# A change to a kernel

A Trainium2 kernel in raw Bass. Each change is traced through the code before it is run; then its result is given, and at the end why.

## The inputs

From the reference program:

~~~python
D_MODEL = 1024
BATCH = 1
SEQ = 1024
DEPTH = 2
N_MIXERS = 2
PLE_DIM = 256
CONV_DIM = D_MODEL
CONV_WIDTH = 31
HEAD_DIM = 64
HEADS_PER_GROUP = 8
DILATION_GROUPS = ((128, 1), (512, 4), (2048, 16))
N_GROUPS = len(DILATION_GROUPS)
QKV_DIM = N_GROUPS * HEADS_PER_GROUP * HEAD_DIM
ATTN_OUT_DIM = HEADS_PER_GROUP * HEAD_DIM
BLOCK = 128
ROPE_THETA = 500000.0
ROT_DIM = HEAD_DIM // 4
EPS = 1e-6
NEG_INF = -1e30
N_CONV_LAYERS = (DEPTH + 1) // 2
N_ATTN_LAYERS = DEPTH // 2
OUT_SCALE = (2.0 * DEPTH) ** -0.5
PLE_SCALE = 0.5
DEPTH_2 = 1
GRID_W = 64
NA_HEADS = 8
NA_HEAD_DIM = 64
NA_WIDTH = NA_HEADS * NA_HEAD_DIM
NA_ROWS = 8
NA_COLS = 16
RET_HEADS = 4
RET_QK_DIM = 64
RET_V_DIM = 2 * RET_QK_DIM
RET_QK_WIDTH = RET_HEADS * RET_QK_DIM
RET_V_WIDTH = RET_HEADS * RET_V_DIM
RET_CHUNK = 128
ROPE_BASE = 10000.0
MIX_WIDTH = NA_WIDTH + RET_V_WIDTH
IN_WIDTH = 3 * NA_WIDTH + 2 * RET_QK_WIDTH + 2 * RET_V_WIDTH
D_FF = 4 * D_MODEL
NEG = -1e30
F32 = jnp.float32
def setup_inputs(seed=0):
    out = dict(first_inputs(seed))
    for name, value in second_inputs(seed + 1).items():
        if name != "x":
            out[name + "_2"] = value
    return out
def setup_inputs(seed=0):
    import zlib
    import numpy as np
    out = dict(_drawn_inputs(seed))
    spreads = {}
    factors = {'norm_g': 8.0,
     'conv_dw_b': 6.37,
     'conv_ln_g': 8.0,
     'conv_ln_b': 8.0,
     'attn_q_norm': 8.0,
     'attn_k_norm': 8.0,
     'ple_norm_g': 64.0,
     'na_rpb_2': 200.0,
     'ret_norm_gain_2': 51.17,
     'norm_mix_2': 10.303,
     'norm_mlp_2': 51.744,
     'norm_final_2': 19.182}
    for name, (base, spread) in spreads.items():
        noise = np.random.default_rng([zlib.crc32(name.encode()), seed]).standard_normal(out[name].shape)
        drawn = base * np.exp(spread * noise) if base else spread * noise
        out[name] = __import__('jax').numpy.asarray(drawn.astype(out[name].dtype))
    for name, factor in factors.items():
        out[name] = (out[name] * factor).astype(out[name].dtype)
    return out
~~~

## The kernel

This version passes the check below. Parts that the changes do not touch are left out, as marked.

~~~python
from collections import defaultdict
from contextlib import ExitStack, contextmanager
import concourse.bass as bass
from concourse import mybir
F32 = mybir.dt.float32
F32R = mybir.dt.float32r
I32 = mybir.dt.int32
ALU = mybir.AluOpType
ACT = mybir.ActivationFunctionType
AX = mybir.AxisListType
P = 128
D = 1024
T = 1024
KT = D // P
HALF = 512
PLE_K = 2
# ... lines 17 to 22 stand in the diff
GRID_W = 64
NA_ROWS = 8
RET_HEADS = 4
FF_CHUNKS = 4
EPS = 1e-6
NEG = -1e30
SCALE = HD**-0.5
ROUND = 12582912.0
PI = 3.1415925
INV_TWO_PI = 0.15915494309189535
# ... lines 33 to 36 left out
POOL_TAPS = 11
# ... lines 38 to 40 left out
W_TILES = {"conv_in": 24, "conv_out": 8, "ple0": 8, "attn": PAIRS * 10, "attn_out": 4, "ple1": 8,
           "na": PAIRS * 3, "ret": 12, "mix_out": 8, "mlp": 64}
# ... lines 43 to 57 left out
class Tally:
# ... lines 59 to 63 left out
    def now(self, name, back=0):
        at = self.base[name] - back
        for i, per in self.loops:
            at = i * per.get(name, 0) + at
        return at
    def next(self, name, n=1):
        self.base[name] += n
        return self.now(name)
    @contextmanager
    def loop(self, eng, count, **per):
        start = dict(self.base)
        with eng.Fori(0, count) as i:
            self.loops.append((i, per))
            yield i
            self.loops.pop()
        found = {k: v - start.get(k, 0) for k, v in self.base.items() if v != start.get(k, 0)}
        assert found == per, f"one pass raises {found}"
        for k, v in per.items():
            self.base[k] = start.get(k, 0) + count * v
class Region:
    def __init__(self, nc, *spans):
        self.nc, self.spans = nc, [list(s) for s in spans]
    def take(self, name, shape, dt=F32):
        n = 4
        for x in shape[1:]:
            n *= x
        for span in self.spans:
            if span[1] - span[0] >= n:
                at = span[0]
                span[0] += -(-n // 32) * 32
                self.at = at
                return self.nc.alloc_sbuf_tensor_at(name, shape, dt, offset=at)
        raise ValueError(f"no room for {name}")
def build(nc, x, p, positions, vecs, dw, w, wp, rpb, decay, masks, na_masks, rot, mats, diffs, stats_dram, out,
          stop=99):
    with ExitStack() as ctx:
# ... lines 100 to 104 left out
        S = Semaphores()
# ... lines 106 to 108 left out
        KB = 1024
        X0, HA0, HB0, W0, M0 = base, base + 32 * KB, base + 96 * KB, base + 160 * KB, base + 184 * KB
# ... lines 111 to 124 left out
        ones = rm.take("ones", [P, P])
        ident = rm.take("ident", [P, P])
        head_ones = rm.take("head_ones", [P, P])
        perm = rm.take("perm", [P, P])
# ... lines 129 to 135 left out
        def col(name, k=0, n=1):
            return vec[:, VEC[name] + k:VEC[name] + k + n]
        def dcol(name, k):
            return vec[:, bass.ds(k + VEC[name], 1)]
        rc = Region(nc, (X0, HA0))
# ... lines 141 to 149 left out
        ry = Region(nc, (HB0, W0))
        Y = ry.take("Y", [P, KT, T])
        G = ry.take("G", [P, KT, T])
        def side(tag, at):
            a = Region(nc, (at + 28 * KB, at + 32 * KB)).take(f"p_{tag}0", [P, T])
            b = Region(nc, (at + 60 * KB, at + 64 * KB)).take(f"p_{tag}1", [P, T])
            return a, b
        ra = Region(nc, (HB0, W0), (free0, end))
        y_at = ra.take("y_at", [P, PAIRS, T])
        qT, kT, vT, q_in, k_in, cosT, sinT = (
# ... lines 160 to 165 stand in the diff
        st_x = ra.take("st_x", [P, GROUPS, GROUPS, BLOCKS, 2, 2])
        cw = ra.take("cw", [P, 3, GROUPS * GROUPS * BLOCKS * 2])
        q_root = ra.take("q_root", [P, T])
        at_q = Region(nc, (ra.at, ra.at + 4 * KB))
        sc = [at_q.take(f"sc{i}", [P, 2, 2 * P]) for i in range(2)]
# ... lines 171 to 177 stand in the diff
        mix = rmix.take("mix", [P, KT, T])
        nqT, nkT, nvT = (rmix.take(n, [P, T]) for n in ("nqT", "nkT", "nvT"))
        nV = rmix.take("nV", [P, BLOCKS, P])
        na_mask = rmix.take("na_mask", [P, NA_ALL + NA_INNER, GRID_W])
        bias = [rmix.take(f"bias{h}", [P, NA_ALL + NA_INNER, GRID_W]) for h in range(2)]
        nO = rmix.take("nO", [P, BLOCKS, 2, HD])
        NK = 5 * P
# ... lines 185 to 187 left out
        rr = Region(nc, (HA0 + 32 * KB, HB0), (free0, end))
# ... lines 189 to 193 left out
        d_neg = Region(nc, (rr.at, rr.at + 8 * KB)).take("d_neg", [P, SPAN])
# ... lines 195 to 198 left out
        p_a, p_b = side("A", HA0), side("B", HB0)
        AB = [ctx.enter_context(nc.psum_tensor(f"ps_{n}", [P, T], F32)) for n in "AB"]
        CD = [ctx.enter_context(nc.psum_tensor(f"ps_{n}", [P, T], F32)) for n in "CD"]
# ... lines 202 to 204 left out
        def attn_keys(g, b):
            own = (b, 1, P if g < 2 else 2 * P)
# ... lines 207 to 214 left out
        def stats_moves(tile, own, g):
            tile = tile.rearrange("p b h s -> p b (h s)")
            d = stats_dram[g]
            if own == 0:
                return [(tile, d.rearrange("(b p) s -> p b s", p=P))]
            if own == 1:
                return [(tile[:, c::2, :], d[c * HALF:(c + 1) * HALF].rearrange("(p r) s -> p r s", r=4))
                        for c in range(2)]
            d = d.rearrange("(i b r) s -> r i b s", b=BLOCKS, r=2)
            return [(tile[c * HD:(c + 1) * HD], d[c]) for c in range(2)]
        @block.sync
        def _(sp):
            n = Tally()
            def weight_pair(t):
                for q in range(2):
                    sp.wait_ge(S[f"w_ready{q}"], n.now(f"w_ready{q}"))
# ... lines 231 to 235 left out
            sp.dma_start(ones[:, :], mats[0]).then_inc(S["ones_loaded"], 16)
# ... lines 237 to 240 left out
            sp.dma_start(ident[:, :], mats[1]).then_inc(S["ident_loaded"], 16)
            sp.dma_start(head_ones[:, :], mats[2]).then_inc(S["head_ones_loaded"], 16)
            sp.dma_start(perm[:, :], mats[3]).then_inc(S["perm_loaded"], 16)
            with n.loop(sp, N_USE // 2 - 1, w_ready0=1, w_ready1=1) as i:
                weight_pair(i * 2 + 2)
            if stop == 2:
# ... lines 247 to 249 left out
                sp.wait_ge(S["stored"], 16 * PAIRS)
# ... lines 251 to 269 left out
        def _(pool):
# ... lines 271 to 273 left out
            def split_lo(q):
                pool.wait_ge(S["w_rounded"], n.next("w_rounded"))
                pool.tensor_tensor(w_lo[q][:, :, :], w_raw[q][:, :, :], w_hi[q][:, :, :].bitcast(F32),
                                   ALU.subtract).then_inc(S[f"w_ready{q}"], 1)
# ... lines 278 to 285 left out
            def add_taps(u, part, first=False):
                for j in range(ADD_ENDS[part], ADD_ENDS[part + 1]):
                    if j == 0:
                        pool.wait_ge(S["tap_product"], n.next("tap_product"))
                        if not first:
                            pool.wait_ge(S["y_ready"], n.now("y_ready"))
                            n.next("y_ready")
                    pool.wait_ge(S["tap_product"], n.next("tap_product"))
                    if j > 0:
                        pool.wait_ge(S["pool_tap"], n.now("pool_tap"))
                    pool.tensor_tensor(accp[u][:, :], (tap_out[0] if j == 0 else accp[u])[:, :],
                                       tap_out[(j + 1) % 2][:, :], ALU.add).then_inc(S["pool_tap"], 1)
# ... lines 298 to 313 left out
            for k in range(KT):
                pool.wait_ge(S["z_hi"], k + 1)
                pool.tensor_tensor(HA[1][:, k, :], Y[:, k, :], HA[0][:, k, :].bitcast(F32),
                                   ALU.subtract).then_inc(S["z_ready"], 1)
# ... lines 318 to 320 left out
            with n.loop(pool, (N_USE - W_TILES["conv_in"]) // 2 - 1, w_loaded0=16, w_loaded1=16, lin_done0=1,
                        lin_done1=1, w_rounded=2):
# ... lines 323 to 325 left out
            for i, k in enumerate(POOL_OUT):
                pool.wait_ge(S["out_gained"], i + 1)
                pool.tensor_tensor(X[:, k, :], X[:, k, :], rstd[:, :], ALU.mult).then_inc(S["pool_out_ready"], 1)
        @block.tensor
        def _(pe):
            n = Tally()
            def take_ab():
                b = n.ab
                n.ab ^= 1
                pe.wait_ge(S[f"ab_free{b}"], n.now(f"ab_free{b}"))
                n.next(f"ab_free{b}")
                return b
            def take_cd():
                b = n.cd
                n.cd ^= 1
                pe.wait_ge(S[f"cd_free{b}"], n.now(f"cd_free{b}"))
                n.next(f"cd_free{b}")
                return b
# ... lines 344 to 362 left out
            def column_sums(src, m, b, first=True, last=True):
                for c in range(2):
                    cols = slice(c * HALF, (c + 1) * HALF)
                    op = pe.matmul(CD[b][:, cols], m[:, :], src[:, cols], start=first, stop=last)
                return op
            def norm_stats():
                pe.wait_ge(S["ssum_added"], n.next("ssum_added", KT))
                column_sums(ssum, ones, take_cd()).then_inc(S["stats_done"], 1)
# ... lines 371 to 391 left out
            for k in range(KT):
                pe.wait_ge(S["y_sq_ready"], k + 1)
                column_sums((sq, ta)[k % 2], ones, b, k == 0, k == KT - 1).then_inc(S["y_sq_used"], 1)
# ... lines 395 to 427 left out
            def scores(u, keys, q, k):
# ... lines 429 to 436 left out
                op.then_inc(S["scores_done"], 1)
# ... lines 438 to 442 left out
            def values(u, b, keys, t, v):
                h, bq = UNITS[u]
                k0, nk = keys(bq)
                pe.wait_ge(S["turned_copied"], n.next("turned_copied"))
# ... lines 447 to 450 left out
            def attention(keys, q, k, v_t, s, t, v):
                slots = {}
                for u in range(len(UNITS) + 2):
# ... lines 454 to 457 left out
                    if 1 <= u <= len(UNITS):
                        pe.wait_ge(S["probs_ready"], n.next("probs_ready"))
# ... lines 460 to 464 left out
            def dilated(g):
                slots = {}
                for u in range(BLOCKS + 2):
                    if u < BLOCKS:
                        k0, nk, _ = attn_keys(g, u)
                        b = take_ab()
                        for h in range(2):
                            rows = slice(HD * h, HD * h + HD)
                            op = pe.matmul(AB[b][:, h * HALF:h * HALF + nk * P], qT[rows, u * P:(u + 1) * P],
                                           kT[rows, k0 * P:(k0 + nk) * P], start=True, stop=True)
                        op.then_inc(S["scores_done"], 1)
                    if u == 1:
                        turn(lambda c: vT[:, c * P:(c + 1) * P], BLOCKS)[1].then_inc(S["v_turned"], 1)
                    if 1 <= u <= BLOCKS:
                        pe.wait_ge(S["probs_ready"], n.next("probs_ready"))
# ... lines 480 to 482 left out
                    if u >= 2:
                        k0, nk, _ = attn_keys(g, u - 2)
                        pe.wait_ge(S["turned_copied"], n.next("turned_copied"))
                        for h in range(2):
                            for c in range(nk):
                                at = (h * nk + c) * P
                                op = pe.matmul(CD[slots[u - 2]][:, T - P + HD * h:T - P + HD * h + HD],
# ... lines 490 to 511 stand in the diff
                b = take_cd()
                for c in range(2):
                    half = CD[b][:, c * HALF:(c + 1) * HALF]
                    todo = [(0, 4 * c + i, half[:, i * P:(i + 1) * P], ident[:, :]) for i in range(4)]
                    todo += [(1, 2 * r + c, half.rearrange("p (t r) -> p r t", r=4)[:, r, :], ident[:, :])
                             for r in range(4)]
                    todo += [(2, r // 2, half.rearrange("p (t r) -> p r t", r=16)[:, r, :],
                              ident[:, (r % 2) * HD + c * 32:(r % 2) * HD + c * 32 + 32]) for r in range(16)]
                    for i, (g, blk, dst, sel) in enumerate(todo):
                        op = pe.matmul(dst, O[:, g, blk, :], sel, start=(i == 0), stop=(i == len(todo) - 1),
                                       skip_group_check=True)
                op.then_inc(S["combined"], 1)
            def pair(last):
                for g in range(GROUPS):
                    if g > 0:
                        qkv(g % 2, g)
                    pe.wait_ge(S["qk_ready"], n.next("qk_ready"))
                    dilated(g)
                linear(1, HA)
                if not last:
                    qkv(0, 0)
                combine()
# ... lines 534 to 541 stand in the diff
            if stop < 3:
                return
            def ys_ready(k):
                pe.wait_ge(S["ys_ready"], k + 1)
            def out_half(t, half, pre=None):
                if half == 0:
                    pe.wait_ge(S[f"w_ready{t}"], n.next(f"w_ready{t}"))
                b = take_ab()
                for k in range(PAIRS):
                    if pre:
                        pre(k)
                    op = products(b, t, YS, [k], w0=half * PAIRS, first=(k == 0), last=(k == PAIRS - 1))
# ... lines 554 to 566 left out
            with n.loop(pe, PAIRS // 2, w_ready0=3, w_ready1=3, ab_free0=19, ab_free1=19, cd_free0=18, cd_free1=18,
                        probs_ready=32, turned_copied=32, nO_scaled=2):
# ... lines 569 to 571 left out
                        .then_inc(S["combined"], 1)
                for t in range(2):
                    linear(t, HB)
                    linear(t ^ 1, HB)
                    if t == 1:
                        turn_out()
# ... lines 578 to 584 stand in the diff
                    pe.wait_ge(S[f"ab_free{b}"], n.now(f"ab_free{b}"))
                bq = linear(0, HB)
                bk = linear(1, HB)
                evacuated(bq)
                column_sums(rqT, perm, take_cd()).then_inc(S["rq_swapped"], 1)
                evacuated(bk)
                column_sums(rkT, perm, take_cd()).then_inc(S["rk_swapped"], 1)
# ... lines 592 to 596 left out
                v_copied = n.now(f"cd_free{turned}")
                pe.wait_ge(S["rqk_ready"], n.next("rqk_ready"))
                for h in range(2):
                    rows = slice(HD * h, HD * h + HD)
                    slots = []
                    for jt in range(BLOCKS + 1):
# ... lines 603 to 610 left out
                        if jt == 1:
                            pe.wait_ge(S[f"cd_free{turned}"], v_copied)
# ... lines 613 to 622 left out
                    pe.wait_ge(S[f"cd_free{out_b}"], n.now(f"cd_free{out_b}"))
                    column_sums(r_m1, ones, take_cd()).then_inc(S["r_sum"], 1)
# ... lines 625 to 631 left out
                    column_sums(r_root, ones, take_cd()).then_inc(S["r_var"], 1)
# ... lines 633 to 659 left out
        def _(act):
# ... lines 661 to 664 left out
            def after(name):
                act.wait_ge(S[name], n.next(name))
# ... lines 667 to 674 left out
            def next_cd():
                b = n.cd
                n.cd ^= 1
                n.next(f"cd_free{b}")
                return b, S[f"cd_free{b}"]
            def inverse_root(dst, b, scale, done):
                act.activation(dst, CD[b][:, :], ACT.Ln, scale=scale, bias=eps[:, :]).then_inc(S[f"cd_free{b}"], 1)
                act.wait_ge(S[f"cd_free{b}"], n.now(f"cd_free{b}"))
                act.activation(dst, dst, ACT.Exp, scale=-0.5).then_inc(S[done], 1)
# ... lines 684 to 687 left out
            def absorb(gain, hi, xs):
                settle()
                act.activation(hi, xs, ACT.Identity, scale=gain).then_inc(S["hi_ready"], 1)
                act.wait_ge(S["ssum_added"], n.now("ssum_added"))
# ... lines 692 to 711 left out
            def tap_products(u, c, part):
                if part == 0:
                    act.wait_ge(S["glu_ready"], n.next("glu_ready"))
                    act.wait_ge(S["tap_product"], n.now("tap_product"))
# ... lines 716 to 719 left out
                for j in range(TAP_ENDS[part], TAP_ENDS[part + 1]):
                    at = CONV_W - POOL_TAPS + j
                    if j != 1:
                        sums = 0 if j == 0 else max(j - 2, 1)
                        act.wait_ge(S["pool_tap"], n.now("pool_tap") + sums)
                    act.activation(tap_out[j % 2][:, :], ypad[u][:, at:at + T], ACT.Identity,
                                   scale=act_dw[:, at:at + 1]).then_inc(S["tap_product"], 1)
# ... lines 727 to 751 left out
            with n.loop(act, KT // 2 - 1, ab_free0=3, ab_free1=3, w_loaded0=48, w_loaded1=48, lin_done0=3,
                        lin_done1=3, glu_ready=2, act_dw_ready=2, pool_tap=2 * (POOL_TAPS - 1),
# ... lines 754 to 765 left out
            act.activation(ssum[:, :], CD[b][:, :], ACT.Identity, scale=1.0 / D).then_inc(free, 1)
# ... lines 767 to 774 left out
            for k in range(KT + 1):
                if k < KT:
                    after("ln_scaled")
                    act.activation(Y[:, k, :], Y[:, k, :], ACT.Silu, scale=col("ln_g", k),
                                   bias=col("ln_b", k)).then_inc(S["ln_silu"], 1)
# ... lines 780 to 816 left out
            def attention(keys, s, t, v, stats):
                def probabilities(u):
# ... lines 819 to 821 left out
                    act.activation(s[u % 2][:, 0:nk * P], s[u % 2][:, 0:nk * P], ACT.Exp, scale=-1.0,
                                   bias=stats(h, bq, 0), accum_out=stats(h, bq, 1)).then_inc(S["probs_ready"], 1)
# ... lines 824 to 827 left out
                act.copy(v[:, :, :].rearrange("p b d -> p (b d)"), CD[b][:, :]).then_inc(free, 1)
                for u in range(len(UNITS)):
# ... lines 830 to 834 left out
                    act.copy(t[u % 2][:, 0:nk * P], CD[b][:, 0:nk * P]).then_inc(S["turned_copied"], 1)
# ... lines 836 to 839 left out
            def dilated(g):
                def probabilities(u):
                    nk = attn_keys(g, u)[1]
                    after_ab()
                    for h in range(2):
                        s = sc[u % 2][:, h, 0:nk * P]
                        op = act.activation(s, s, ACT.Exp, scale=-1.0, bias=st[:, g, u, h, 0:1],
                                            accum_out=st[:, g, u, h, 1:2])
                    op.then_inc(S["probs_ready"], 1)
# ... lines 849 to 852 left out
                act.copy(V[:, :, :].rearrange("p b d -> p (b d)"), CD[b][:, :]).then_inc(free, 1)
                for u in range(BLOCKS):
# ... lines 855 to 857 left out
                    if u >= 2:
                        after("unit_done")
                    act.copy(pt[u % 2][:, 0:2 * nk * P], CD[b][:, 0:2 * nk * P]).then_inc(S["turned_copied"], 1)
                    if u + 2 < BLOCKS:
                        probabilities(u + 2)
# ... lines 863 to 893 stand in the diff
                after("shift_ready")
                act.activation(cw[:, 0, :], cw[:, 0, :], ACT.Exp).then_inc(S["share_ready"], 1)
                if not last:
                    roots()
# ... lines 898 to 906 stand in the diff
            pair(PAIRS - 1, last=True)
            if stop < 3:
                return
            b = n.cd ^ 1
            act.wait_ge(S[f"cd_free{b}"], n.now(f"cd_free{b}"))
            for k in range(PAIRS):
# ... lines 913 to 919 left out
            def load_bias(pair):
                for h in range(2):
                    for d0, count, at in ((1, NA_ALL, 0), (3, NA_INNER, NA_ALL)):
                        for par in (1, 0):
                            row = (pair * 2 + h) * RPB_HEAD + ((d0 - par) * RPB_ROW + RPB_COLS // 2)
                            src = bass.AP(tensor=rpb.tensor, offset=row,
                                          ap=[[RPB_COLS - 1, GRID_W], [RPB_ROW, count], [1, GRID_W]])
                            act.dma_start(bias[h][par * GRID_W:(par + 1) * GRID_W, at:at + count, :], src) \
                                .then_inc(S["bias_loaded"], 16)
            n.next("combined", PAIRS)
            with n.loop(act, PAIRS // 2, ab_free0=19, ab_free1=19, cd_free0=18, cd_free1=18, v_turned=2,
                        turned=32, unit_done=32, combined=2) as i:
                for t in range(2):
# ... lines 933 to 937 left out
                              lambda h, bq, w: nst[:, h, w, bq:bq + 1])
                    if t == 0:
                        load_bias(pair + 1)
                    after("combined")
                    b, free = next_cd()
# ... lines 943 to 949 stand in the diff
            act.wait_ge(S["decay_loaded"], 16)
            act.activation(lg[:, :, :], lg[:, :, :], ACT.Exp).then_inc(S["gamma_ready"], 1)
            act.wait_ge(S["gamma_ready"], 1)
            act.activation(lg[:, :, :], lg[:, :, :], ACT.Ln, scale=-1.0, bias=1.0).then_inc(S["gamma_ready"], 1)
            act.wait_ge(S["gamma_ready"], 2)
            with n.loop(act, RET_HEADS // 2, ab_free0=11, ab_free1=11, cd_free0=5, cd_free1=5, v_turned=2,
# ... lines 956 to 958 left out
                def gate(h):
                    pass_ab()
                    after_ab()
                    g = mix[:, i * 2 + h + PAIRS, :]
# ... lines 963 to 967 left out
                def values_turned():
                    after("v_turned")
                    b, free = next_cd()
                    act.copy(rV[:, :, :].rearrange("p b d -> p (b d)"), CD[b][:, :]).then_inc(free, 1)
                def head_out():
# ... lines 973 to 975 left out
                    act.activation(r_m1[:, :], CD[b][:, :], ACT.Identity, scale=SCALE).then_inc(free, 1)
                def squares():
                    b, free = next_cd()
                    act.wait_ge(free, n.now(f"cd_free{b}"))
# ... lines 980 to 1003 left out
            for k in range(KT):
                if k >= PAIRS:
                    act.wait_ge(S["r_out"], k - PAIRS + 1)
# ... lines 1007 to 1011 left out
            def up():
                for t in range(KT):
                    after_ab()
                    act.wait_ge(S["u_ready"], n.now("u_ready"))
# ... lines 1016 to 1023 left out
            act.wait_ge(S["u_ready"], n.now("u_ready"))
# ... lines 1025 to 1035 left out
        def _(dve):
            n = Tally()
            def after(name, count=1):
                dve.wait_ge(S[name], n.next(name, count))
# ... lines 1040 to 1044 left out
            def next_cd():
                b = n.cd
                n.cd ^= 1
                n.next(f"cd_free{b}")
                return b, S[f"cd_free{b}"]
# ... lines 1050 to 1052 left out
            def step(op):
                op.then_inc(S["dve_step"], 1)
                dve.wait_ge(S["dve_step"], n.next("dve_step"))
            def absorb(gain, h, k, xs):
                after("hi_ready")
                dve.scalar_tensor_tensor(h[1][:, k, :], xs, gain, h[0][:, k, :].bitcast(F32), ALU.mult,
                                         ALU.subtract).then_inc(S["h_ready"], 1)
                after("sq_ready")
                dve.wait_ge(S["ssum_added"], n.now("ssum_added"))
                dve.tensor_tensor(ssum[:, :], ssum[:, :], sq[:, :], ALU.add).then_inc(S["ssum_added"], 1)
# ... lines 1063 to 1079 left out
            def evacuate(dst, q, ps=None):
                after(f"lin_done{q}")
                b, free = next_ab()
                dve.tensor_tensor(dst, AB[b][:, :] if ps is None else ps(AB[b]),
                                  rstd[:, :] if ps is None else ps(rstd), ALU.mult).then_inc(free, 1)
# ... lines 1085 to 1087 left out
            def taps(u, c, part):
                for j in range(ENDS[part], ENDS[part + 1]):
                    tap, win = dw_col(c, j), ypad[u][:, j:j + T]
                    acc = (Y[:, c, :], acc1[:, :])[j % 2]
                    dve.wait_ge(S["dve_tap"], n.now("dve_tap", 1))
# ... lines 1093 to 1100 left out
                if part == 2:
                    dve.wait_ge(S["dve_tap"], n.now("dve_tap"))
                    dve.tensor_tensor(Y[:, c, :], Y[:, c, :], acc1[:, :], ALU.add).then_inc(S["dve_tap"], 1)
                    dve.wait_ge(S["dve_tap"], n.next("dve_tap"))
            def add_others(u, c):
                after("pool_tap", POOL_TAPS - 1)
                dve.tensor_tensor(Y[:, c, :], Y[:, c, :], accp[u][:, :], ALU.add).then_inc(S["y_ready"], 1)
                dve.wait_ge(S["y_ready"], n.next("y_ready"))
            def gated_values(u, q, between=lambda: None):
                b = evacuate(ypad[u][:, PAD:], q)
                dve.wait_ge(S[f"ab_free{b}"], n.now(f"ab_free{b}"))
# ... lines 1112 to 1147 left out
            dve.wait_ge(free, n.now(f"cd_free{b}"))
            for k in range(KT):
                dve.tensor_tensor(Y[:, k, :], Y[:, k, :], ssum[:, :], ALU.subtract).then_inc(S["y_centred"], 1)
# ... lines 1151 to 1153 left out
            for k in range(KT + 1):
                if k < KT:
                    dve.tensor_tensor(Y[:, k, :], Y[:, k, :], ssum[:, :], ALU.mult).then_inc(S["ln_scaled"], 1)
# ... lines 1157 to 1162 left out
            def absorb_sum(name, h, halves=False):
                clear_sum()
                per = dict(half_done=1, lin_done0=1) if halves else dict(lin_done0=1, lin_done1=1)
                def one(m, done):
                    after(done)
                    b, free = next_ab()
                    dve.tensor_tensor(X[:, m, :], X[:, m, :], AB[b][:, :], ALU.add).then_inc(free, 1)
                    dve.wait_ge(free, n.now(f"ab_free{b}"))
# ... lines 1171 to 1180 left out
            def gated_side(name, h):
# ... lines 1182 to 1184 left out
                with n.loop(dve, KT // 2, ab_free0=2, ab_free1=2, hi_ready=2, sq_ready=2, ssum_added=2, lin_done0=1,
                            lin_done1=1, side_gate=2, side_done=2, x_new=2) as i:
                    for t in range(2):
# ... lines 1188 to 1192 left out
                        dve.tensor_tensor(ta[:, :], AB[b][:, :], ta[:, :], ALU.mult).then_inc(free, 1)
                        dve.wait_ge(free, n.now(f"ab_free{b}"))
                        dve.tensor_tensor(X[:, m, :], X[:, m, :], ta[:, :], ALU.add).then_inc(S["x_new"], 1)
# ... lines 1196 to 1204 left out
            def attention(keys, s, bias_of, out_of, stats):
                def softmax_input(u):
# ... lines 1207 to 1213 left out
                    dve.tensor_tensor_reduce(s[u % 2][:, 0:nk * P], AB[b][:, 0:nk * P], bias_of(h, bq), -SCALE,
                                             3e38, ALU.add, ALU.min, stats(h, bq, 0)).then_inc(free, 1)
# ... lines 1216 to 1218 left out
                for u in range(len(UNITS)):
# ... lines 1220 to 1223 left out
                    dve.tensor_copy(out_of(*UNITS[u]), CD[b][:, OC:T]).then_inc(free, 1)
                after("turned", 2)
            def dilated(g):
                def softmax_input(u):
                    _, nk, m = attn_keys(g, u)
                    after("scores_done")
# ... lines 1230 to 1233 left out
                    for h in range(2):
                        op = dve.tensor_tensor_reduce(sc[u % 2][:, h, 0:nk * P],
                                                      AB[b][:, h * HALF:h * HALF + nk * P], mask[:, m:m + nk * P],
                                                      -SCALE, 3e38, ALU.add, ALU.min, st[:, g, u, h, 0:1])
# ... lines 1238 to 1240 left out
                next_cd()
                for u in range(BLOCKS):
                    if u + 2 < BLOCKS:
                        softmax_input(u + 2)
                    after("unit_done")
                    b, free = next_cd()
# ... lines 1247 to 1269 stand in the diff
                after("sin_ready")
                dve.wait_ge(S["mask_loaded"], 16)
            def qkv(q, g, between=None):
                evacuate(q_in[:, :], q)
# ... lines 1274 to 1282 stand in the diff
                dve.tensor_tensor(grouped(g, vT), by_residue(g, AB[b]), by_residue(g, rstd), ALU.mult) \
                    .then_inc(free, 1)
            def pair(j, last):
                for g in range(GROUPS):
                    if g > 0:
                        qkv(g % 2, g)
                    dilated(g)
                evacuate(y_at[:, j, :], 1)
                after("stats_seen", 240)
                neg, den = (st_x[:, :, :, :, :, w].rearrange("p l g b h -> p l g (b h)") for w in range(2))
                least = cw[:, 1, 0:48].rearrange("p (l b) -> p l b", l=GROUPS)
                e = cw[:, 0, :].rearrange("p (l g b) -> p l g b", l=GROUPS, g=GROUPS)
                ed = cw[:, 2, :].rearrange("p (l g b) -> p l g b", l=GROUPS, g=GROUPS)
                step(dve.tensor_reduce(least, neg.rearrange("p l g b -> p l b g"), AX.X, ALU.min))
                for l in range(GROUPS):
                    op = dve.tensor_tensor(e[:, l], least[:, l].unsqueeze(1).to_broadcast([P, GROUPS, 16]),
                                           neg[:, l], ALU.subtract)
                    if l < GROUPS - 1:
                        step(op)
                op.then_inc(S["shift_ready"], 1)
                after("share_ready")
                for l in range(GROUPS):
                    step(dve.tensor_tensor(ed[:, l], e[:, l], den[:, l], ALU.mult))
                step(dve.tensor_reduce(least, ed.rearrange("p l g b -> p l b g"), AX.X, ALU.add))
                step(dve.reciprocal(least, least))
                for l in range(GROUPS):
                    step(dve.tensor_tensor(least[:, l], least[:, l], e[:, l, l], ALU.mult))
                for l in range(GROUPS):
                    o = O[:, l].rearrange("p b (h d) -> p (b h) d", h=2)
                    op = dve.tensor_tensor(o, o, least[:, l].unsqueeze(2).to_broadcast([P, 16, HD]), ALU.mult)
                    if l < GROUPS - 1:
                        step(op)
                op.then_inc(S["O_scaled"], 1)
                if not last:
                    qkv(0, 0)
                after("combined")
                after("gate_silu")
# ... lines 1320 to 1328 stand in the diff
            if stop < 3:
                dve.memset(ssum[:,0:1], 0.0).then_inc(S["dbg"],1)
                return
            for k in range(PAIRS):
                dve.wait_ge(S["ys_hi"], k + 1)
                dve.tensor_tensor(YS[1][:, k, :], y_at[:, k, :], YS[0][:, k, :].bitcast(F32),
                                  ALU.subtract).then_inc(S["ys_ready"], 1)
# ... lines 1336 to 1342 left out
            with n.loop(dve, PAIRS // 2, ab_free0=19, ab_free1=19, cd_free0=18, cd_free1=18, lin_done0=3, lin_done1=3,
                        bias_loaded=256, dve_step=6, scores_done=32, turned=32, unit_done=32):
                q = 0
                for _ in range(2):
# ... lines 1347 to 1360 left out
                    for b in range(2):
                        dve.wait_ge(S[f"cd_free{b}"], n.now(f"cd_free{b}"))
                    step(dve.reciprocal(nst[:, :, 1, :], nst[:, :, 1, :]))
                    scale = nst[:, :, 1, :].rearrange("p h b -> p b h").unsqueeze(3)
                    dve.tensor_tensor(nO[:, :, :, :], nO[:, :, :, :], scale.to_broadcast([P, BLOCKS, 2, HD]),
                                      ALU.mult).then_inc(S["nO_scaled"], 1)
                    next_cd()
            for b in range(2):
                dve.wait_ge(S[f"cd_free{b}"], n.now(f"cd_free{b}"))
# ... lines 1370 to 1372 left out
            with n.loop(dve, RET_HEADS // 2, ab_free0=11, ab_free1=11, cd_free0=5, cd_free1=5, lin_done0=3,
                        lin_done1=3, rq_swapped=1, rk_swapped=1, dve_step=9, diffs_loaded=32, decay_ready=2,
# ... lines 1375 to 1377 left out
                for name, t in (("rq_swapped", rqT), ("rk_swapped", rkT)):
# ... lines 1379 to 1381 left out
                    dve.tensor_tensor(r_m1[:, :], CD[b][:, :], rsin[:, :], ALU.mult).then_inc(free, 1)
                    dve.wait_ge(free, n.now(f"cd_free{b}"))
# ... lines 1384 to 1394 left out
                def less_mean():
                    after("r_sum")
                    b, free = next_cd()
                    dve.scalar_tensor_tensor(r_m1[:, :], CD[b][:, :], -1.0 / P, r_m1[:, :], ALU.mult,
                                             ALU.add).then_inc(free, 1)
                def finish(h):
# ... lines 1401 to 1404 left out
                    dve.scalar_tensor_tensor(gate, r_m1[:, :], dcol("ret_gain", i * 2 + h), gate, ALU.mult,
                                             ALU.mult).then_inc(S["r_out"], 1)
                    dve.wait_ge(S["r_out"], n.next("r_out"))
                def decayed(h):
                    after("decay_ready")
                    for jt in range(BLOCKS):
# ... lines 1411 to 1414 left out
                        at = (BLOCKS - 1 - jt) * P
                        dve.tensor_tensor(sd[:, jt % 2, :], AB[b][:, :], decay_t[:, at:at + T],
                                          ALU.mult).then_inc(free, 1)
# ... lines 1418 to 1438 left out
            for k in range(KT):
                dve.wait_ge(S["mix_hi"], k + 1)
                dve.tensor_tensor(HB[1][:, k, :], mix[:, k, :], HB[0][:, k, :].bitcast(F32),
                                  ALU.subtract).then_inc(S["mix_ready"], 1)
# ... lines 1443 to 1447 left out
            def up():
                for t in range(KT):
                    after(f"lin_done{t % 2}")
                    b, free = next_ab()
                    dve.scalar_tensor_tensor(ta[:, :], AB[b][:, :], 0.0, rstd[:, :], ALU.max,
                                             ALU.mult).then_inc(free, 1)
                    after("u_hi")
                    dve.tensor_tensor(HB[1][:, t, :], sq[:, :], HB[0][:, t, :].bitcast(F32),
                                      ALU.subtract).then_inc(S["u_ready"], 1)
            def down(t):
                after(f"lin_done{t % 2}")
                b, free = next_ab()
                dve.tensor_tensor(X[:, t, :], X[:, t, :], AB[b][:, :], ALU.add).then_inc(free, 1)
# ... lines 1461 to 1466 left out
            for t in range(KT + 1):
                if t < KT:
                    down(t)
                if t >= 1:
                    after("sq_ready")
                    dve.wait_ge(S["ssum_added"], n.now("ssum_added"))
                    dve.tensor_tensor(ssum[:, :], ssum[:, :], (sq, ta)[(t - 1) % 2][:, :],
                                      ALU.add).then_inc(S["ssum_added"], 1)
# ... lines 1475 to 1477 left out
            for k in DVE_OUT:
                dve.scalar_tensor_tensor(X[:, k, :], X[:, k, :], col("final", k), rstd[:, :], ALU.mult,
                                         ALU.mult).then_inc(S["out_ready"], 1)
def _tables():
# ... lines 1482 to 1484 left out
    own = np.where(i[None, :] <= i[:, None], 0, NEG)
    prev = np.where(i[None, :] >= i[:, None], 0, NEG)
    pair = np.where((i[None, :] <= i[:, None]) & (i[None, :] // HD == i[:, None] // HD), 0, NEG)
    masks = np.concatenate([prev, own, pair], axis=1).astype(f32)
    row, c = i // GRID_W, i % GRID_W
    first = np.clip(c - 8, 0, GRID_W - 16)
    k = np.arange(GRID_W)
    seen = (k[None, :] >= first[:, None]) & (k[None, :] < first[:, None] + 16)
    rows = np.arange(-4, 6)
    near = (rows[None, :] >= row[:, None] - 4) & (rows[None, :] < row[:, None] + 4)
    every = np.broadcast_to(seen[:, None, :], (P, NA_ALL, GRID_W))
    inner = seen[:, None, :] & near[:, :, None]
    na_masks = np.where(np.concatenate([every, inner], axis=1), 0, NEG).astype(f32)
    inv = 1.0 / (f32(10000.0) ** (np.arange(0, HD, 2, dtype=f32) / f32(HD)))
    ang = (inv.astype(f32)[i % HD % (HD // 2)][:, None] * np.arange(T, dtype=f32)[None, :]).astype(f32)
    rot = np.stack([np.cos(ang.astype(np.float64)), np.sin(ang.astype(np.float64))]).astype(f32)
    def swap(half):
        m = np.zeros((P, P), f32)
        for o in range(P):
            d = o % HD
            if d < half:
                m[o + half, o] = -1.0
            elif d < 2 * half:
# ... lines 1508 to 1518 stand in the diff
    def tiles(m):
        kk, mm = m.shape
        return np.ascontiguousarray(m.reshape(kk // P, P, mm // P, P).transpose(2, 1, 0, 3))
    masks, na_masks, rot, mats, diffs, inv_freq = _tables()
    ci, ai, wi = tiles(a["conv_w_in"][0]), tiles(a["attn_w_in"][0]), tiles(a["w_in_2"][0])
# ... lines 1524 to 1532 left out
    for j in range(PAIRS):
        w += [ai[k * 12 + g * 4 + j] for g in range(GROUPS) for k in range(3)] + [ai[36 + j]]
    w += list(ao) + list(ple[1])
    w += [wi[k * 4 + j] for j in range(PAIRS) for k in range(3)]
# ... lines 1537 to 1546 left out
    vecs = np.concatenate(
        [cols(v) for v in (a["norm_g"][0], a["ple_norm_g"][0], a["norm_g"][1], a["ple_norm_g"][1], a["norm_mix_2"][0],
                           a["norm_mlp_2"][0], a["norm_final_2"], a["conv_dw_b"][0], a["conv_ln_g"][0],
                           a["conv_ln_b"][0], a["ret_norm_gain_2"][0], np.tile(a["attn_q_norm"][0], 2),
                           np.tile(a["attn_k_norm"][0], 2), inv_freq)], axis=1)
    decay = np.stack([a["ret_decay_fwd_2"][0], a["ret_decay_bwd_2"][0]])
    out = {
# ... lines 1554 to 1560 left out
        "rpb": np.tile(a["na_rpb_2"][0], (1, 1, GRID_W)),
# ... lines 1562 to 1578 left out
~~~

## The check

Each version is built for the chip and then run in the instruction-level simulator with its race detector on. The run must end, and the outputs must be finite and agree with the reference within bounds. A version can fail by a data race, a semaphore race, a deadlock, NaN or inf, wrong values, a read of memory that it has not written, or a refusal by the build. The simulator fills memory that was never written with NaN and refuses most reads of bytes that still belong to an earlier tile.

## Change 1, to the kernel above

~~~diff
--- before.py
+++ after.py
@@ -17,6 +17,7 @@
 CONV_W = 31
 PAD = CONV_W - 1
 HD = 64
+ROT_HALF = HD // 8
 PAIRS = 4
 GROUPS = 3
 BLOCKS = T // P
@@ -160,6 +161,8 @@
             ra.take(n, [P, T]) for n in ("qT", "kT", "vT", "q_in", "k_in", "cosT", "sinT"))
         V = ra.take("V", [P, BLOCKS, P])
         O = ra.take("O", [P, GROUPS, BLOCKS, P])
+        in_o = Region(nc, (ra.at, ra.at + 8 * KB))
+        turn_of, turns = in_o.take("turn_of", [P, T]), in_o.take("turns", [P, T])
         tmp = ra.take("tmp", [P, T])
         mask = ra.take("mask", [P, 3 * P])
         st = ra.take("st", [P, GROUPS, BLOCKS, 2, 2])
@@ -171,7 +174,6 @@
         k_root = ra.take("k_root", [P, T])
         at_k = Region(nc, (ra.at, ra.at + 4 * KB))
         pt = [at_k.take(f"pt{i}", [P, 4 * P]) for i in range(2)]
-        m1 = vT
         pos_i = Region(nc, (HB0 + 16 * KB, W0)).take("pos_i", [P, T], I32)
         YS = split_pair("YS", HB0 + 32 * KB, PAIRS)
         rmix = Region(nc, (HA0, HB0), (free0, end))
@@ -490,22 +492,20 @@
                                                pt[u % 2][:, at:at + P], V[:, k0 + c, HD * h:HD * h + HD],
                                                start=(c == 0), stop=(c == nk - 1))
                         op.then_inc(S["unit_done"], 1)
-            def rope_parts(src, name):
+            def head_squares(name):
                 pe.wait_ge(S[name + "_sq"], n.next(name + "_sq"))
                 column_sums(tmp, head_ones, take_cd()).then_inc(S[name + "_sum"], 1)
-                pe.wait_ge(S[name + "_gained"], n.next(name + "_gained"))
-                column_sums(src, perm, take_cd()).then_inc(S[name + "_swapped"], 1)
             def qkv(q, g, first=False):
                 if first:
                     opening(q, HA)
                 else:
                     linear(q, HA)
                 linear(q ^ 1, HA)
-                rope_parts(q_in, "q")
+                head_squares("q")
                 pe.wait_ge(S[f"w_ready{q}"], n.next(f"w_ready{q}"))
                 b = take_ab()
                 products(b, q, HA, range(KT // 2), last=False)
-                rope_parts(k_in, "k")
+                head_squares("k")
                 products(b, q, HA, range(KT // 2, KT), first=False).then_inc(S[f"lin_done{q}"], 1)
             def combine():
                 pe.wait_ge(S["O_scaled"], n.next("O_scaled"))
@@ -534,8 +534,8 @@
             for name in ("head_ones_loaded", "perm_loaded", "ident_loaded"):
                 pe.wait_ge(S[name], 16)
             qkv(0, 0, first=True)
-            with n.loop(pe, PAIRS - 1, w_ready0=5, w_ready1=5, ab_free0=17, ab_free1=17, cd_free0=20, cd_free1=20,
-                        q_sq=3, q_gained=3, k_sq=3, k_gained=3, qk_ready=3, probs_ready=24, turned_copied=24,
+            with n.loop(pe, PAIRS - 1, w_ready0=5, w_ready1=5, ab_free0=17, ab_free1=17, cd_free0=17, cd_free1=17,
+                        q_sq=3, k_sq=3, qk_ready=3, probs_ready=24, turned_copied=24,
                         O_scaled=1):
                 pair(last=False)
             pair(last=True)
@@ -578,7 +578,6 @@
                     linear(t, HB)
                     attention(lambda bq: NA_KEYS[bq][:2], nqT, nkT, nvT, nsc, npt, nV)
                 turn_out()
-            pe.wait_ge(S["rperm_loaded"], 16)
             with n.loop(pe, RET_HEADS // 2, w_ready0=3, w_ready1=3, ab_free0=11, ab_free1=11, cd_free0=5, cd_free1=5,
                         rqk_ready=1, r_sq_ready=2):
                 def evacuated(b):
@@ -863,31 +862,37 @@
                 after("unit_done")
                 after("unit_done")
             def roots():
-                for name, src, root in (("q", q_in, q_root), ("k", k_in, k_root)):
+                for name, src, root, dst in (("q", q_in, q_root, qT), ("k", k_in, k_root, kT)):
                     after_ab()
                     act.activation(tmp[:, :], src[:, :], ACT.Square).then_inc(S[name + "_sq"], 1)
                     act.activation(src[:, :], src[:, :], ACT.Identity, scale=col(name + "_gain")) \
                         .then_inc(S[name + "_gained"], 1)
+                    after(name + "_gained")
+                    for at in (0, HD):
+                        for d, e in ((0, ROT_HALF), (ROT_HALF, 0)):
+                            act.dma_start(dst[at + d:at + d + ROT_HALF, :], src[at + e:at + e + ROT_HALF, :]) \
+                                .then_inc(S[name + "_swapped"], 16)
                     after(name + "_sum")
                     b, _ = next_cd()
                     inverse_root(root[:, :], b, 1.0 / HD, name + "_root_ready")
-                    next_cd()
                 pass_ab()
             def pair(j, last):
+                def load_stats(g):
+                    act.wait_ge(S["stats_stored"], n.now("stats_stored"))
+                    for own in range(GROUPS):
+                        for dst, src in stats_moves(st_x[:, own, g], own, g):
+                            act.dma_start(dst, src).then_inc(S["stats_seen"], 16)
+                            n.next("stats_seen", 16)
                 for g in range(GROUPS):
                     if g > 0:
                         roots()
+                        load_stats(g - 1)
                     dilated(g)
                     act.wait_ge(S["probs_ready"], n.next("probs_ready", BLOCKS))
                     for src, dst in stats_moves(st[:, g], g, g):
                         act.dma_start(dst, src).then_inc(S["stats_stored"], 16)
                         n.next("stats_stored", 16)
-                act.wait_ge(S["stats_stored"], n.now("stats_stored"))
-                for own in range(GROUPS):
-                    for g in range(GROUPS):
-                        for dst, src in stats_moves(st_x[:, own, g], own, g):
-                            act.dma_start(dst, src).then_inc(S["stats_seen"], 16)
-                            n.next("stats_seen", 16)
+                load_stats(GROUPS - 1)
                 after_ab()
                 settle()
                 act.activation(y_at[:, j, :], y_at[:, j, :], ACT.Silu).then_inc(S["gate_silu"], 1)
@@ -898,9 +903,10 @@
                 next_cd()
             roots()
             after("angle_ready")
-            act.activation(cosT[:, :], qT[:, :], ACT.Sin, scale=0.5).then_inc(S["half_sin"], 1)
-            act.activation(sinT[:, :], qT[:, :], ACT.Sin).then_inc(S["sin_ready"], 1)
-            with n.loop(act, PAIRS - 1, ab_free0=17, ab_free1=17, cd_free0=20, cd_free1=20, q_sum=3, k_sum=3,
+            act.activation(cosT[:, :], turn_of[:, :], ACT.Sin, scale=0.5).then_inc(S["half_sin"], 1)
+            act.activation(sinT[:, :], turn_of[:, :], ACT.Sin).then_inc(S["sin_ready"], 1)
+            with n.loop(act, PAIRS - 1, ab_free0=17, ab_free1=17, cd_free0=17, cd_free1=17, q_sum=3, k_sum=3,
+                        q_gained=3, k_gained=3,
                         v_turned=3, turned=24, unit_done=24, probs_ready=24, stats_stored=80, stats_seen=240,
                         shift_ready=1) as j:
                 pair(j, last=False)
@@ -943,7 +949,6 @@
                     settle()
                     act.copy(mix[:, pair, :], CD[b][:, :]).then_inc(free, 1)
             act.wait_ge(free, n.now(f"cd_free{b}"))
-            act.dma_start(perm[:, :], mats[4]).then_inc(S["rperm_loaded"], 16)
             act.dma_start(rcos[:, :], rot[0]).then_inc(S["rcos_loaded"], 16)
             act.dma_start(rsin[:, :], rot[1]).then_inc(S["rsin_loaded"], 16)
             act.dma_start(lg[:, :, :], decay).then_inc(S["decay_loaded"], 16)
@@ -1247,23 +1252,22 @@
                     dve.tensor_copy(O[:, g, u, :], CD[b][:, T - P:T]).then_inc(free, 1)
                 after("turned", 2)
             def rope(name, src, root, dst, g):
-                after(name + "_swapped")
                 step(dve.tensor_tensor(src[:, :], src[:, :], cosT[:, :], ALU.mult))
-                b, free = next_cd()
-                dve.tensor_tensor(m1[:, :], CD[b][:, :], sinT[:, :], ALU.mult).then_inc(free, 1)
-                dve.wait_ge(free, n.now(f"cd_free{b}"))
-                step(dve.tensor_tensor(src[:, :], src[:, :], m1[:, :], ALU.add))
+                after(name + "_swapped", 4 * 16)
+                step(dve.tensor_tensor(dst[:, :], dst[:, :], sinT[:, :], ALU.mult))
+                step(dve.tensor_tensor(src[:, :], src[:, :], dst[:, :], ALU.add))
+                next_cd()
                 after(name + "_root_ready")
                 return dve.tensor_tensor(grouped(g, dst), by_residue(g, src), by_residue(g, root), ALU.mult)
             def rotary_tables():
                 dve.wait_ge(S["pos_loaded"], 16)
-                step(dve.tensor_copy(kT[:, :], pos_i[:, :]))
-                step(dve.tensor_scalar(qT[:, :], kT[:, :], col("inv_freq"), None, ALU.mult))
-                step(dve.tensor_scalar(kT[:, :], qT[:, :], INV_TWO_PI, ROUND, ALU.mult, ALU.add))
-                step(dve.tensor_scalar(kT[:, :], kT[:, :], ROUND, None, ALU.subtract))
+                step(dve.tensor_copy(turns[:, :], pos_i[:, :]))
+                step(dve.tensor_scalar(turn_of[:, :], turns[:, :], col("inv_freq"), None, ALU.mult))
+                step(dve.tensor_scalar(turns[:, :], turn_of[:, :], INV_TWO_PI, ROUND, ALU.mult, ALU.add))
+                step(dve.tensor_scalar(turns[:, :], turns[:, :], ROUND, None, ALU.subtract))
                 for part in TWO_PI_PARTS:
-                    step(dve.scalar_tensor_tensor(qT[:, :], kT[:, :], -part, qT[:, :], ALU.mult, ALU.add))
-                dve.tensor_scalar(qT[:, :], qT[:, :], PI, -PI, ALU.min, ALU.max).then_inc(S["angle_ready"], 1)
+                    step(dve.scalar_tensor_tensor(turn_of[:, :], turns[:, :], -part, turn_of[:, :], ALU.mult, ALU.add))
+                dve.tensor_scalar(turn_of[:, :], turn_of[:, :], PI, -PI, ALU.min, ALU.max).then_inc(S["angle_ready"], 1)
                 after("half_sin")
                 step(dve.tensor_tensor(cosT[:, :], cosT[:, :], cosT[:, :], ALU.mult))
                 step(dve.tensor_scalar(cosT[:, :], cosT[:, :], -2.0, 1.0, ALU.mult, ALU.add))
@@ -1274,9 +1278,7 @@
                 evacuate(k_in[:, :], q ^ 1)
                 if between:
                     between()
-                next_cd()
                 step(rope("q", q_in, q_root, qT, g))
-                next_cd()
                 rope("k", k_in, k_root, kT, g).then_inc(S["qk_ready"], 1)
                 after(f"lin_done{q}")
                 b, free = next_ab()
@@ -1320,9 +1322,11 @@
                 b, free = next_cd()
                 dve.tensor_tensor(y_at[:, j, :], CD[b][:, :], y_at[:, j, :], ALU.mult).then_inc(free, 1)
                 dve.wait_ge(free, n.now(f"cd_free{b}"))
+            for dst in (qT, kT):
+                step(dve.memset(dst[:, :], 0.0))
             qkv(0, 0, rotary_tables)
-            with n.loop(dve, PAIRS - 1, ab_free0=17, ab_free1=17, cd_free0=20, cd_free1=20, lin_done0=5, lin_done1=5,
-                        q_swapped=3, k_swapped=3, q_root_ready=3, k_root_ready=3, dve_step=28, scores_done=24,
+            with n.loop(dve, PAIRS - 1, ab_free0=17, ab_free1=17, cd_free0=17, cd_free1=17, lin_done0=5, lin_done1=5,
+                        q_swapped=192, k_swapped=192, q_root_ready=3, k_root_ready=3, dve_step=34, scores_done=24,
                         turned=24, unit_done=24, stats_seen=240, share_ready=1, gate_silu=1, combined=1) as j:
                 pair(j, last=False)
             pair(PAIRS - 1, last=True)
@@ -1508,11 +1512,12 @@
                 m[o - half, o] = 1.0
         return m
     heads = (i[:, None] // HD == i[None, :] // HD).astype(f32)
-    mats = np.stack([np.ones((P, P), f32), np.eye(P, dtype=f32), heads, swap(8), swap(HD // 2)])
+    mats = np.stack([np.ones((P, P), f32), np.eye(P, dtype=f32), heads, swap(HD // 2)])
     span = T + (BLOCKS - 1) * P
     diffs = (np.arange(span)[None, :] - (BLOCKS - 1) * P - i[:, None]).astype(f32)
     rope_inv = 1.0 / (f32(500000.0) ** (np.arange(0, 16, 2, dtype=f32) / f32(16)))
-    inv_freq = np.where(i % HD < 16, rope_inv.astype(f32)[i % 8], 0).astype(f32)
+    sign = np.where(i % HD < ROT_HALF, -1, 1)
+    inv_freq = np.where(i % HD < 2 * ROT_HALF, sign * rope_inv.astype(f32)[i % ROT_HALF], 0).astype(f32)
     return masks, na_masks, rot, mats, diffs, inv_freq
 def _layout(a):
     import numpy as np
~~~

### Trace

1. Hunks in order.
- Constants: `ROT_HALF = 8`.
- SBUF: `turn_of` and `turns` (4 KiB each) aliased onto `O`; `m1 = vT` removed.
- PE: `rope_parts` becomes `head_squares`. The perm matmul, the `_gained` wait and the PE `_swapped` increment are gone.
- PE loop counts: `cd_free` 20 to 17, `q_gained`/`k_gained` dropped. The `rperm_loaded` wait is removed.
- ACT `roots`: waits for its own `_gained`, then issues four DMAs from `q_in`/`k_in` rows into `qT`/`kT` rows, 16 each on `_swapped`. One `next_cd` is dropped.
- ACT `pair`: `load_stats(g)` is spread over the groups. The Sin activations read `turn_of`; loop counts follow; the second perm load is removed.
- DVE `rope`: cos product first, then the `_swapped` wait for 64, then a sin product in `dst`. `rotary_tables` uses the new tiles; two `next_cd` calls are dropped; `qT` and `kT` are memset to zero; counts change.
- Host: `mats` holds four matrices, and `inv_freq` carries a sign.

2. Space and aliasing. `O` is 3·8·128·4 = 12288 bytes. `ra.at` is its start, so `in_o` covers its first 8192 bytes. The writers of `turn_of`/`turns` are DVE steps in `rotary_tables`, and the readers are DVE and the two Sin activations. DVE goes on to wait for `half_sin` and `sin_ready`, and writes `O` only in `dilated`. Closed.

3. CD rotation. One `qkv` formerly took four CD slots on PE and now takes two. Three calls per loop pass give 6 fewer, 3 per bank: 20 to 17. ACT has one `next_cd` per name. DVE has one in each `rope`. The prologue call takes two, so parity is kept. Closed.

4. DVE step count. `rope` had two `step` calls and now has three. Two ropes times three groups add 6: 28 to 34. The `_swapped` count is 3·64 = 192 per name. Four DMAs share one semaphore, but the wait is for the full 64, and the next group's DMAs come only after another evacuation by DVE, which follows the wait in program order. No partial count can satisfy it. Closed.

5. Are the DMA'd rows and the rest of `dst` defined? DMAs fill rows 0..7 from 8..15, 8..15 from 0..7, and the same at 64. The other rows are zero from the memset at first, then finite results of the preceding group. There `inv_freq` is 0, so `sinT` is 0 and the product is 0. The first rows get angle −θ: x[d]cos − x[d+8]sin. Rows 8..15 get x[d]cos + x[d−8]sin. The arithmetic matches a rotation.

6. Does the DMA write into `qT` meet PE's reads for the previous group's scores? ACT's `dilated` ends with two `after("unit_done")`; the last `unit_done` follows all score matmuls on PE, whose matmuls complete in program order. `kT` is the same. For the first group, the memsets are stepped before `evacuate`, and ACT's `after_ab` follows that. Closed.

7. Stats. Per g the moves are 1 + 2 + 2 = 5, so 80 on `stats_seen`, and 240 over three groups. `load_stats(g - 1)` waits for the cumulative `stats_stored` value after g−1's stores. In the next pair, DVE's reads of `st_x` precede its next `qkv(0, 0)`, which ACT's loads at g = 1 follow. Closed.

8. The perm change. `mats[3]` is now `swap(32)`, loaded once on SP and waited for by PE through `perm_loaded` before the first `qkv`. The attention code no longer reads `perm`, and the retention code wants that matrix. Closed.

9. What orders DVE's first product with ACT's use of the same tile? DVE executes:
`step(dve.tensor_tensor(src[:, :], src[:, :], cosT[:, :], ALU.mult))`
`after(name + "_swapped", 4 * 16)`
The write to `q_in` or `k_in` precedes the only swap wait. ACT meanwhile performs Square reading `src`, Identity with gain reading and writing `src`, and then DMAs reading rows of `src`. Formerly `after(name + "_swapped")` came first, and PE raised it only after `_gained`, so it ordered all ACT accesses before the DVE write.

10. Is there another edge? For the first `qkv`, `between` is `rotary_tables`, whose `half_sin` wait follows `roots()` on ACT. That orders Square and the gain ahead of DVE. It does not order the DMAs: ACT only issues them, and nothing waits for `_swapped` except the late DVE wait. The Trainium skill's DMA page ("DMA: Bandwidth & Descriptors") says that only the full completion count shows that a transfer has landed. The DMA read of `q_in` against DVE's in-place write is therefore unordered already here, though in time the DMA may well have finished.

11. A later group, g = 1. DVE runs `evacuate(q_in)`, `evacuate(k_in)` and then `rope("q", ...)`, with `between` absent. `evacuate` waits for `lin_done`, which PE raises after matmuls that have no dependence on ACT's gain of `q_in`. The DVE loop's counts name no `q_gained` or `k_gained`. Thus q's gain and DMAs are unordered with the cos product, although k's projection gives ACT time.

12. The k tile at g = 1. DVE passes `q_root_ready`, does the grouped multiply of 1024 columns, then writes `k_in * cosT`. ACT raises `q_root_ready` with its Exp, and only then starts k: Square of 1024 columns, Identity in place on `k_in`, `after("k_gained")`, and the four DMAs. An activation takes about 1.1 µs and DVE's fp32 multiply about 1.2 µs. DVE's write to `k_in` therefore falls in the middle of ACT's Square or gain. The `k_swapped` wait comes only after that write. There is true overlap here, not merely a missing edge.

13. Could q's wait serve k? `q_swapped` is raised by q's DMAs, issued before ACT touches `k_in`. `q_root_ready` also precedes it. Neither orders k's accesses.

14. Weighing. Counts, space, rotation and table aliasing hold. The in-place cos product in `rope` is unordered with the swap DMAs' reads in the first call, and with ACT's Square and gain on `k_in` in later groups. No wait can hang on it, so the run would go on to wrong values if unchecked, but the race detector meets the conflict earlier. The forecast is a data race on `q_in`/`k_in`.

Verdict before the run: it fails with a data race (chance of passing: 4 in 100).

### Result

The version failed with a data race.

~~~text
RaceCondition: Single-core race (core 0)
WRITE(qT_84) without proper synchronization with prior op WRITE(pos_i_106) that updates pos_loaded to 16, but this WRITE only waited on pos_loaded >= 0. The prior op is SDMA packets on HWDGE queue of Activation (qActDynamicHW) engines 0,1,2,3,4,5,6,7,8,9,10,11,12,13,14,15 (#19 on engine 0).
Prior Instruction I-8017 : ACT DMACopy out=[dt.int32@pos_i_106_set:[[1024, 128], [1, 1024]]] in=[dt.int32@positions_dram_set:[[0, 128], [1, 1024]]] queue=qActDynamicHW mode=Copy oob_is_err=True cce_op=AluOpType.bypass single_packet=False ant_dge_precooked=True  update:S[pos_loaded]+=16
Current Instruction I-10405 : DVE Memset wait:S[rstd_ready]>=3 out=[dt.float32@qT_84_set:[[1024, 128], [1, 1024]]] mode=Const constant=0  update:S[dve_step]++1
~~~

## Trying a fix

The message sets DVE's new memset of `qT` against ACT's load of `pos_i`, whose `pos_loaded` DVE has not awaited. `y_at` fills 16 KiB from HB0, so `qT` starts at HB0 + 16 KB, where `pos_i` is placed. The added `for dst in (qT, kT)` loop runs before `rotary_tables`, which waits and copies the positions out; even a landed load would be zeroed. A repair must wait, copy to `turns`, then clear. Moving the wait and copy ahead of the loop also keeps the clears before the evacuation that releases ACT's swaps. The hazard of steps 9 to 12 is separate: `rope` writes `src` before awaiting `_swapped`. That wait moves up, since full completion covers the squares, the gain and the DMAs' reads.

~~~diff
--- before.py
+++ after.py
@@ -1253,6 +1253,6 @@
                 after("turned", 2)
             def rope(name, src, root, dst, g):
+                after(name + "_swapped", 4 * 16)
                 step(dve.tensor_tensor(src[:, :], src[:, :], cosT[:, :], ALU.mult))
-                after(name + "_swapped", 4 * 16)
                 step(dve.tensor_tensor(dst[:, :], dst[:, :], sinT[:, :], ALU.mult))
                 step(dve.tensor_tensor(src[:, :], src[:, :], dst[:, :], ALU.add))
@@ -1261,6 +1261,4 @@
                 return dve.tensor_tensor(grouped(g, dst), by_residue(g, src), by_residue(g, root), ALU.mult)
             def rotary_tables():
-                dve.wait_ge(S["pos_loaded"], 16)
-                step(dve.tensor_copy(turns[:, :], pos_i[:, :]))
                 step(dve.tensor_scalar(turn_of[:, :], turns[:, :], col("inv_freq"), None, ALU.mult))
                 step(dve.tensor_scalar(turns[:, :], turn_of[:, :], INV_TWO_PI, ROUND, ALU.mult, ALU.add))
@@ -1323,4 +1321,6 @@
                 dve.tensor_tensor(y_at[:, j, :], CD[b][:, :], y_at[:, j, :], ALU.mult).then_inc(free, 1)
                 dve.wait_ge(free, n.now(f"cd_free{b}"))
+            dve.wait_ge(S["pos_loaded"], 16)
+            step(dve.tensor_copy(turns[:, :], pos_i[:, :]))
             for dst in (qT, kT):
                 step(dve.memset(dst[:, :], 0.0))
~~~

The stepped copy now follows the load and precedes both clears, while `_swapped` precedes every DVE write to `src`. Counts and space stay the same: the copy and clears lie outside the loop, and `rope` keeps three steps and one wait of 64. ACT reaches the swaps from evacuations already issued, so no wait should cycle. The risk is earlier use of the `turns` bytes, where `rstd_ready` likely covers the old readers, or another hidden fault. Chance of passing: 80 in 100.

The patched version passed the check.

The run confirms the build and both reordered places together; it was not run on a chip, and neither repair was tested alone. The patch cures the fault and keeps the DMA swap. It gives up the cos product's overlap with the swap DMAs, and has DVE wait for the positions before `qkv`. The try's "A repair must wait, copy to `turns`, then clear" is too strict: a `pos_i` placed on bytes that the clears do not touch would also remove the reported conflict. The forecast's "`_swapped` precedes every DVE write to `src`" holds only for the writes in `rope`: `evacuate` writes `q_in` and `k_in` earlier. Its "`rstd_ready` likely covers" guesses at left-out lines.

## Why change 1 failed

The deciding rule is the code's overlap: tiles placed by offset share bytes whatever their names. The Trainium skill's DMA page adds that only the full semaphore count shows landed data. Before the change, `tensor_copy` had read the positions before DVE first wrote `qT`. A chip would be harmed: if the load lands first, the table is built from zeroed positions.

For the product in `rope`, the wait must precede the first write to what ACT still reads or writes and its DMAs still read. PE's swap increment, raised after `_gained`, did that before.

The trace in hindsight. Right outcome by a wrong cause. Steps 9 to 14 rest the forecast on `q_in`/`k_in`; the reported pair is `qT` against `pos_i`. The trace never placed `pos_i`.

Step 6, "the memsets are stepped before `evacuate`", holds as an order, and the step answers its own question about PE's reads, but it misses the positions under the memset. Step 2 checked `turn_of` and `turns` but not their source, so its "Closed" for space and aliasing is wrong. Step 14's sum that space and table aliasing hold fails for the same reason. Step 2's "writes `O` only in `dilated`" is also inexact, since `pair` scales `O` in place later, but that does not affect the tables.

The second fault, of steps 9 to 12, follows from the printed code but was not run to a report, since the check stopped earlier. The patched version lacks it, so its pass does not show that fault alone. Step 12's "falls in the middle" is a timing estimate.

To carry over. When a change adds a write to a tile or moves one earlier, compute the tile's address and list every other tile at those bytes. Then check that each access to them is ordered before or after the write, and that no later read still needs the data it overwrites.
